# A change to a kernel

A Trainium2 kernel in raw Bass. Each change is traced through the code before it is run; then its result is given, and at the end why.

## The inputs

From the reference program:

~~~python
D_MODEL = 2048
BATCH = 1
SEQ = 256
DEPTH = 1
MEM_LEN = 256
RMS_EPS = 1e-6
DN_HEAD_DIM = 128
DN_WIDTH = D_MODEL // 2
DN_HEADS = DN_WIDTH // DN_HEAD_DIM
DN_CONV = 4
DN_CHUNK = 64
RW_HEAD_DIM = 64
RW_WIDTH = D_MODEL - DN_WIDTH
RW_HEADS = RW_WIDTH // RW_HEAD_DIM
RW_DECAY_LORA = 64
RW_AAA_LORA = 64
RW_GATE_LORA = 128
RW_GN_EPS = 64e-5
DN_COLS = 4 * DN_WIDTH + 2 * DN_HEADS
RW_COLS = 3 * RW_WIDTH + RW_DECAY_LORA + RW_AAA_LORA + RW_GATE_LORA
IN_COLS = DN_COLS + RW_COLS
XA_HEADS = 4
XA_HEAD_DIM = 128
XA_WIDTH = XA_HEADS * XA_HEAD_DIM
FFN_HIDDEN = 4 * D_MODEL
GROUP_WIDTH = 128
HEAD_DIM = 128
D_GMLP = D_MODEL // 4
D_SB = D_MODEL // 4
D_MIX = D_GMLP + D_SB
N_GMLP_GROUPS = D_GMLP // GROUP_WIDTH
N_SB_HEADS = D_SB // HEAD_DIM
N_MIX_GROUPS = D_MIX // GROUP_WIDTH
D_IN = 2 * D_GMLP + 3 * D_SB
SPLIT_POINTS = (D_GMLP, 2 * D_GMLP, 2 * D_GMLP + D_SB, 2 * D_GMLP + 2 * D_SB)
CHUNK = 128
Q_BLOCK = 128
N_GROUPS = 4
EXPERTS_PER_GROUP = 8
TOP_K = 2
def setup_inputs(seed=0):
    out = dict(first_inputs(seed))
    for name, value in second_inputs(seed + 1).items():
        if name != "x":
            out[name + "_2"] = value
    return out
def setup_inputs(seed=0):
    import zlib
    import numpy as np
    out = dict(_drawn_inputs(seed))
    spreads = {}
    factors = {'dn_norm_w': 4.649,
     'rw_w2': 8.0,
     'rw_a2': 3.218,
     'rw_k_k': 5.137,
     'rw_k_a': 4.595,
     'rw_ln_w': 5.496,
     'rw_ln_b': 6.326,
     'xa_norm_w': 8.0,
     'mem_norm_w': 8.0,
     'ffn_norm_w': 2.835,
     'norm1_g_2': 6.053,
     'gm_norm_g_2': 8.0,
     'gm_bs_2': 4.02,
     'q_norm_g_2': 8.0,
     'k_norm_g_2': 8.0,
     'out_norm_g_2': 5.765,
     'norm2_g_2': 4.299,
     'b_group_2': 8.0,
     'b_route_2': 8.0}
    for name, (base, spread) in spreads.items():
        noise = np.random.default_rng([zlib.crc32(name.encode()), seed]).standard_normal(out[name].shape)
        drawn = base * np.exp(spread * noise) if base else spread * noise
        out[name] = jnp.asarray(drawn.astype(out[name].dtype))
    for name, factor in factors.items():
        out[name] = (out[name] * factor).astype(out[name].dtype)
    return out
~~~

## The kernel

This version passes the check below. Parts that the changes do not touch are left out, as marked.

~~~python
from contextlib import ExitStack
import numpy as np
import concourse.bass as bass
from concourse import mybir
F32 = mybir.dt.float32
F32R = mybir.dt.float32r
ALU = mybir.AluOpType
ACT = mybir.ActivationFunctionType
AX = mybir.AxisListType
P = 128
D = 2048
T = 256
TT = T // P
KC = D // P
UNIT_KC = 8
COLS = 512
# ... lines 17 to 20 left out
HALF_E = float(np.exp(-0.5))
DN_HEADS, DN_DIM = 8, 128
DN_TILES = 24
RW_HEADS, RW_DIM = 16, 64
RW_TILES = 8
# ... lines 26 to 33 left out
ROWS = 32
# ... lines 35 to 53 left out
N_COLS = _at
MOE, _at = {}, 0
for _name, _n in (("slot", MOE_SLOTS), ("fold", ROWS), ("steps", 7), ("start", EXPERTS),
                  ("jump", EXPERTS), ("earlier", EXPERTS + 1), ("tile", 1)):
    MOE[_name] = (_at, _n)
    _at += _n
# ... lines 60 to 66 stand in the diff
N_CONST = _at
N_KEPT = CONST["levels"][0]
class Kit:
    def __init__(self, stream):
        self.stream = stream
        self.inv_fresh = True
        self.norm_uses = self.inv_uses = self.turns = self.dve_at = 0
        self.act_n = self.pe_n = self.pieces = self.row_pieces = 0
# ... lines 75 to 78 left out
        self.eng, self.sem, self.n, self.turn, self.per = eng, sem, 0, None, 0
    def step(self, ins):
        ins.then_inc(self.sem, 1)
        self.n += 1
    def value(self):
        return self.n if self.turn is None else self.turn * self.per + self.n
    def settle(self):
        self.eng.wait_ge(self.sem, self.value())
    def loop(self, turn, per):
        self.turn, self.per, self.start = turn, per, self.n
# ... lines 89 to 94 left out
def col(k, name, n=0):
    at, count = COL[name]
    assert n < count
    return k.cols[:, at + n:at + n + 1]
def cols_of(k, name):
    at, count = COL[name]
    return k.cols[:, at:at + count]
def const(k, name):
    at, n = CONST[name]
    return k.consts[:, at:at + n] if at < N_KEPT else k.mixer_consts[:, at - N_KEPT:at - N_KEPT + n]
def bank(k, b):
    return k.psum[:, b, :]
def features(a):
    return a[:].rearrange("p t n -> p (t n)").rearrange("p (c t) -> p c t", t=T)
def norm_turn(nc, k, src, dst, scale, bias=None, sync=None, await_src=None):
    u = k.norm_uses
    k.norm_uses += 1
    with nc.Block(no_gpsimd_drain=True) as block:
        if sync is not None:
            @block.sync
            def _(sp):
                sync(sp)
        @block.scalar
        def _(act):
# ... lines 119 to 124 left out
            if await_src is not None:
                act.wait_ge(k.consts_in, 48)
            act.activation(k.rms[:, 0:TT], k.ssq[:, 0:TT], ACT.Sqrt, bias=k.eps[:, 0:1], scale=1.0 / D)\
               .then_inc(k.norm_rms, 1)
            for b in range(0, 8, 2):
                act.wait_ge(k.norm_mm, 8 * u + b + 1)
                for c in (2 * b, 2 * b + 1):
                    act.activation(dst[:, c, :], bank(k, b)[:, (c % 2) * T:(c % 2) * T + T], ACT.Identity,
                                   scale=scale(c), bias=0.0 if bias is None else bias(c))
        @block.vector
        def _(dve):
            dve.wait_ge(k.norm_rms, u + 1)
            dve.reciprocal(k.rstd[:, 0:TT], k.rms[:, 0:TT]).then_inc(k.norm_diag, 1)
# ... lines 138 to 141 left out
            for b in range(1, 8, 2):
                dve.wait_ge(k.norm_mm, 8 * u + b + 1)
                for c in (2 * b, 2 * b + 1):
                    ps = bank(k, b)[:, (c % 2) * T:(c % 2) * T + T]
# ... lines 146 to 158 left out
def feature_group(k, pe, unit, rhs, tile, tiles=4):
# ... lines 160 to 167 left out
class SplitTiles:
# ... lines 169 to 178 left out
    def split_input(self, nc, u):
        k = self.k
        with nc.Block(no_gpsimd_drain=True) as block:
            @block.scalar
            def _(act):
                for n in range(2):
                    act.activation(self.u_hi[:, 8 * n:8 * n + 8], u[:, 8 * n:8 * n + 8, :], ACT.Copy)\
                       .then_inc(k.act_sem, 1)
            @block.vector
            def _(dve):
                for n in range(2):
                    dve.wait_ge(k.act_sem, k.act_n + n + 1)
# ... lines 191 to 193 left out
    def high(self, act, x, halves, turn=None):
        k, at = self.k, self.at
        for half in halves:
# ... lines 197 to 202 left out
            act.activation(self.w_hi[:, half], self.weights(x, half), ACT.Copy).then_inc(k.piece_high, 1)
    def low(self, dve, x, halves, turn=None):
# ... lines 205 to 210 left out
        k, at = self.k, self.at
# ... lines 212 to 233 left out
        row = 2 * p % UNIT_KC
# ... lines 235 to 237 left out
        with nc.Block(no_gpsimd_drain=True) as block:
            @block.scalar
            def _(act):
                for n in range(2):
                    act.activation(self.x_hi[:, 8 * n:8 * n + 8], x[:, 8 * n:8 * n + 8, :], ACT.Copy)\
                       .then_inc(k.act_sem, 1)
# ... lines 244 to 251 left out
        k, at, n = self.k, self.at, self.PIECES
# ... lines 253 to 268 left out
        k, at, n = self.k, self.at, self.PIECES
# ... lines 270 to 290 left out
def token_group(k, pe, units, lhs, chunks, tile, wait=True):
# ... lines 292 to 296 left out
    for n, (u, row, at_col) in enumerate(units):
# ... lines 298 to 330 left out
    with nc.Block(no_gpsimd_drain=True) as block:
# ... lines 332 to 427 left out
        self.k, self.io, self.sums, self.cols = k, io, sums, cols
# ... lines 429 to 480 left out
    first, _ = STREAM["dn"]
    f0 = k.ft
    with nc.Block(no_gpsimd_drain=True) as block:
# ... lines 484 to 549 left out
    with nc.Block(no_gpsimd_drain=True) as block:
# ... lines 551 to 592 left out
    with nc.Block(no_gpsimd_drain=True) as block:
# ... lines 594 to 611 left out
    with nc.Block(no_gpsimd_drain=True) as block:
        @block.scalar
        def _(act):
            act.activation(k.qk_ssq[:], k.qk_ssq[:], ACT.Sqrt, bias=k.eps[:, 0:1])
# ... lines 616 to 623 left out
    with nc.Block(no_gpsimd_drain=True) as block:
# ... lines 625 to 645 left out
    with nc.Block(no_gpsimd_drain=True) as block:
# ... lines 647 to 662 left out
def deltanet_tile(nc, k, t, v_tm, k_tm, KQ, kT, X, dec, dec_rhs, state, zs, out):
    s = k.dve_steps
    le, gt = const(k, "tri_le"), const(k, "tri_gt")
    with nc.Block(no_gpsimd_drain=True) as block:
        @block.vector
        def _(dve):
            s.eng = dve
            s.step(dve.tensor_tensor(dec_rhs[:], le.unsqueeze(1).broadcast_to([P, 8, P]),
                                     k.g[:, t, :].unsqueeze(2).broadcast_to([P, 8, P]), ALU.mult))
            s.settle()
# ... lines 673 to 682 left out
    with nc.Block(no_gpsimd_drain=True) as block:
        @block.tensor
        def _(pe):
            for b in range(2):
                pe.matmul(bank(k, 4 + b), gt, dec_rhs[:, 4 * b:4 * b + 4, :].rearrange("p h n -> p (h n)"),
                          start=True, stop=True).then_inc(k.pe_sem, 1)
        @block.scalar
        def _(act):
            act.activation(k.egc[:], bank(k, 7)[:, 0:16], ACT.Exp)
            for b in range(2):
                act.wait_ge(k.pe_sem, k.pe_n + b + 1)
                act.activation(dec[:, 4 * b:4 * b + 4, :].rearrange("p h n -> p (h n)"), bank(k, 4 + b), ACT.Exp)
# ... lines 695 to 704 left out
    with nc.Block(no_gpsimd_drain=True) as block:
        @block.vector
        def _(dve):
            s.eng = dve
            for a in range(2):
                s.step(dve.tensor_tensor(X[:, :, a, :], X[:, :, a, :], dec[:], ALU.mult))
            s.settle()
# ... lines 712 to 716 left out
        def _(pe):
            for h in range(8):
                pe.matmul(bank(k, b0 + h // 4)[:, (h % 4) * P:(h % 4 + 1) * P], lhs(h), rhs[:, h, :],
                          start=True, stop=True)
        return _
    two = [k.psum[:, b:b + 2, :].rearrange("p b (h n) -> p (b h) n", n=P) for b in (0, 2, 4, 6)]
    if t:
        with nc.Block(no_gpsimd_drain=True) as block:
            block.tensor(product(lambda h: kT[:, h, t, :], state, 0))
    with nc.Block(no_gpsimd_drain=True) as block:
# ... lines 727 to 738 left out
    with nc.Block(no_gpsimd_drain=True) as block:
        block.tensor(product(lambda h: k.inv_u[:, h, :], R, 2))
    with nc.Block(no_gpsimd_drain=True) as block:
        @block.scalar
        def _(act):
            act.activation(V[:], two[1], ACT.Copy)
    with nc.Block(no_gpsimd_drain=True) as block:
# ... lines 746 to 752 left out
    with nc.Block(no_gpsimd_drain=True) as block:
        @block.scalar
        def _(act):
            if not t:
                act.activation(state[:], two[3], ACT.Copy)
# ... lines 758 to 771 left out
    with nc.Block(no_gpsimd_drain=True) as block:
        @block.scalar
        def _(act):
            act.activation(k.o_ssq[:], k.o_ssq[:], ACT.Sqrt, bias=k.eps[:, 0:1], scale=1.0 / DN_DIM)
    with nc.Block(no_gpsimd_drain=True) as block:
# ... lines 777 to 783 left out
    with nc.Block(no_gpsimd_drain=True) as block:
        @block.tensor
        def _(pe):
            for h in range(8):
                pe.transpose(bank(k, h // 4)[:, (h % 4) * P:(h % 4 + 1) * P], O[:, h, :], const(k, "ident"))
    with nc.Block(no_gpsimd_drain=True) as block:
        @block.vector
        def _(dve):
            s.eng = dve
            s.step(dve.tensor_tensor(out[:, 0:8, t * P:(t + 1) * P], two[0], zs[:, :, t * P:(t + 1) * P], ALU.mult))
            s.settle()
def rwkv_project(nc, k, tiles, u, mix):
    first, _ = STREAM["rw"]
    lora, _ = STREAM["lora"]
    f0 = k.ft
    s = k.dve_steps
    with nc.Block(no_gpsimd_drain=True) as block:
# ... lines 801 to 809 left out
        def _(pe):
# ... lines 811 to 813 left out
            pe.wait_ge(k.loaded[lora % SLOTS], 16 * (lora // SLOTS + 1))
# ... lines 815 to 822 left out
        def _(act):
            with act.Fori(0, 3) as i:
                for m in range(8):
                    tiles.high(act, m, (0, 1), turn=i)
        @block.vector
        def _(dve):
# ... lines 829 to 832 left out
            def shift(ps, less, mu, now, later):
                s.step(dve.tensor_scalar(now, ps[:, 0:T], less, None, ALU.mult))
                s.settle()
                dve.scalar_tensor_tensor(later, ps[:, 0:T - 1], mu, later, ALU.mult, ALU.add).then_inc(k.ft_free, 1)
# ... lines 837 to 848 left out
            for m in range(16, 24):
# ... lines 850 to 852 left out
                shift(bank(k, m % 4), k.one_less_mu[:, m:m + 1], col(k, "mu", m), mix[:, m, :], mix[:, m, 1:T])
                if m < 23:
                    tiles.low(dve, m + 1, (1,))
            for m in range(2):
                dve.wait_ge(k.ft_done, f0 + 24 + m + 1)
                shift(bank(k, m), k.one_less_mu[:, 24 + m:25 + m], col(k, "mu", 24 + m), mix[:, 24 + m, :],
# ... lines 859 to 1000 stand in the diff
    halves, heads = range(2), range(8)
    ts = slice(t * P, (t + 1) * P)
    def rows(h):
        return slice(RW_DIM * (h % 2), RW_DIM * (h % 2) + RW_DIM)
    def own(h):
        return slice(h * RW_DIM, (h + 1) * RW_DIM)
    def pairs(b):
        return bank(k, b)[:, 0:4 * RW_DIM].rearrange("p (h n) -> p h n", n=RW_DIM)
# ... lines 1009 to 1017 left out
    with nc.Block(no_gpsimd_drain=True) as block:
# ... lines 1019 to 1046 left out
    with nc.Block(no_gpsimd_drain=True) as block:
        @block.tensor
        def _(pe):
            for half in halves:
                for h in heads:
                    c, ps = 4 * half + h // 2, pairs(2 * half + h % 2)[:, h // 2, :]
# ... lines 1053 to 1065 left out
            for half in halves:
# ... lines 1067 to 1070 left out
                for h in heads:
                    c, ps = 4 * half + h // 2, pairs(2 * half + h % 2)[:, h // 2, :]
# ... lines 1073 to 1077 left out
            if not t:
                for half in halves:
                    for h in heads:
                        ps = pairs(6 + half)[rows(h), h // 2, :]
# ... lines 1082 to 1091 left out
        def _(act):
            act.wait_ge(k.rw_r, 2 * t + 1)
            for b in range(2):
                act.activation(odd_even(Rs[0], b), pairs(b), ACT.Copy, scale=-1.0).then_inc(k.rw_r_act, 1)
            act.wait_ge(k.rw_u, 2 * t + 1)
            act.activation(Us[0], bank(k, 4), ACT.Copy).then_inc(k.rw_u_act, 1)
            for half in halves:
                act.wait_ge(k.rw_y, 2 * t + half + 1)
                for b in range(2):
                    act.activation(odd_even(ys[half], b), pairs(2 * half + b), ACT.Copy).then_inc(k.rw_y_act, 1)
# ... lines 1102 to 1154 left out
    with nc.Block(no_gpsimd_drain=True) as block:
        @block.sync
        def _(sp):
            with sp.Fori(0, 2) as i:
                for j in range(4):
                    sp.wait_ge(k.tt_done, i * 4 + t0 + 2 * (j // 2 + 1))
                    load_unit(k, sp, i * 4 + first + SLOTS + j, (first + j) % SLOTS)
        @block.tensor
        def _(pe):
            with pe.Fori(0, 2) as i:
                for g in range(2):
                    rows.group(pe, g, turn=i)
        @block.scalar
        def _(act):
            with act.Fori(0, 2) as i:
                for g in range(2):
                    rows.high(act, g, range(8), turn=i)
# ... lines 1172 to 1185 left out
def cross_attention(nc, k, x, scope_sb, mem, h_t, mem_t, mem_in):
# ... lines 1187 to 1194 left out
    with nc.Block(no_gpsimd_drain=True) as block:
        @block.sync
        def _(sp):
            for part, sem, value in (("xk", k.ft_done, f0 + 4), ("xv", k.tt_done, t0 + 2), ("xq", k.ft_done, f0 + 8)):
                for j in range(2):
                    load_next(k, sp, STREAM[part][0] + j, sem, value)
        @block.tensor
        def _(pe):
            feature_group(k, pe, STREAM["xk"][0], mem_t, f0)
            token_group(k, pe, unit_rows(STREAM["xv"][0], KC), mem_t, range(KC), t0)
            feature_group(k, pe, STREAM["xq"][0], h_t, f0 + 4)
        @block.scalar
        def _(act):
            for n in range(8):
                act.wait_ge(k.ft_done, f0 + n + 1)
                act.activation((k_t, q_t)[n // 4][:, n % 4, :], bank(k, n % 4)[:, 0:T], ACT.Copy).then_inc(k.ft_free, 1)
        @block.vector
        def _(dve):
            for n in range(2):
                dve.wait_ge(k.tt_done, t0 + n + 1)
                dve.tensor_copy(v_m[:, n, :], bank(k, 4 + (t0 + n) % 4)).then_inc(k.tt_free, 1)
# ... lines 1216 to 1218 left out
    with nc.Block(no_gpsimd_drain=True) as block:
        @block.tensor
        def _(pe):
            for h in range(XA_HEADS):
                for t in range(TT):
                    mm = pe.matmul(scores[:, h, t, :], q_t[:, h, t * P:(t + 1) * P], k_t[:, h, :], start=True, stop=True)
            mm.then_inc(k.pe_sem, 1)
# ... lines 1226 to 1233 left out
        def _(act):
            act.wait_ge(k.dve_sem, k.dve_steps_before + 2)
            for h in range(XA_HEADS):
                for t in range(TT):
                    act.activation(probs[:, h, t, :], scores[:, h, t, :], ACT.Exp, scale=P ** -0.5,
                                   bias=top[:, h, t:t + 1], accum_out=total[:, h, t:t + 1])
    k.pe_n += 1
    with nc.Block(no_gpsimd_drain=True) as block:
# ... lines 1242 to 1251 left out
    with nc.Block(no_gpsimd_drain=True) as block:
        @block.tensor
        def _(pe):
            for h in range(XA_HEADS):
                for m in range(2):
                    pe.matmul(bank(k, h)[:, 0:T], v_m[:, m, h * P:(h + 1) * P], probs_t[:, h, m, :],
                              start=(m == 0), stop=(m == 1))
    with nc.Block(no_gpsimd_drain=True) as block:
        @block.scalar
        def _(act):
            act.activation(o_t[:], k.psum[:, 0:4, 0:T], ACT.Copy)
    first, t0 = STREAM["xo"][0], k.tt
    with nc.Block(no_gpsimd_drain=True) as block:
        @block.sync
        def _(sp):
            for j in range(2):
                load_next(k, sp, first + j, k.tt_done, t0 + 8)
        @block.tensor
        def _(pe):
            for n in range(4):
                token_group(k, pe, unit_rows(first, 4, per_unit=2, rows_per_chunk=4, at_col=n * COLS), o_t, range(4),
                            t0 + 2 * n)
        @block.vector
        def _(dve):
            for n in range(8):
                dve.wait_ge(k.tt_done, t0 + n + 1)
                at = x[:, n % 2, (n // 2) * COLS:(n // 2 + 1) * COLS]
                dve.tensor_tensor(at, at, bank(k, 4 + (t0 + n) % 4), ALU.add).then_inc(k.tt_free, 1)
# ... lines 1280 to 1283 left out
        self.per = 4 + downs
# ... lines 1285 to 1297 left out
    def at(self, e, per, c=0):
# ... lines 1299 to 1323 left out
def load_weights(two, sp, beside=None):
# ... lines 1325 to 1330 left out
    per, downs = two.per, two.downs
# ... lines 1332 to 1335 left out
    per, downs, before = two.per, two.downs, j - two.parts
    tiles = 8 // downs
# ... lines 1338 to 1357 left out
    f0, t0, at = k.ft, k.tt, two.at
# ... lines 1359 to 1408 left out
        self.taken, self.squared = sem("ffn_taken"), sem("ffn_squared")
# ... lines 1410 to 1455 left out
    with nc.Block(no_gpsimd_drain=True) as block:
        @block.scalar
        def _(act):
            act.activation(u_hi[:], u[:], ACT.Copy).then_inc(k.act_sem, 1)
            act.activation(mod.c_silu[:], cols_of(k, "c"), ACT.Silu)
        @block.vector
        def _(dve):
            dve.wait_ge(k.act_sem, k.act_n + 1)
            dve.tensor_tensor(u_lo[:], u[:], u_hi[:].bitcast(F32), ALU.subtract)
    k.act_n += 1
    order = f.order()
    with nc.Block(no_gpsimd_drain=True) as block:
# ... lines 1468 to 1563 left out
    with nc.Block(no_gpsimd_drain=True) as block:
        @block.sync
        def _(sp):
            sp.dma_start(weight[:], io["final_norm"]).then_inc(k.small_in, 16)
        @block.tensor
        def _(pe):
            for n in range(8):
                pe.matmul(bank(k, n), const(k, "ones"), gates[:, n // 4, n % 4 * COLS:(n % 4 + 1) * COLS], start=True,
                          stop=True).then_inc(k.mod_rows, 1)
# ... lines 1573 to 1596 left out
def second_mixer(nc, k, io, x, h_t, gate, scope_sb, sem):
    s = k.dve_steps
    first, _ = STREAM["w_in_2"]
# ... lines 1600 to 1604 left out
    rows = SplitRows(k, first, lambda n, shape, dtype: split.enter_context(nc.sbuf_tensor(n, shape, dtype)), "in_2")
# ... lines 1606 to 1609 left out
    with nc.Block(no_gpsimd_drain=True) as block:
        @block.sync
        def _(sp):
            sp.dma_start(ws[:], io["gm_ws"]).then_inc(k.small_in, 16)
            sp.dma_start(gm_norm[:], io["gm_norm"]).then_inc(k.small_in, 16)
            for j in range(10):
                load_next(k, sp, first + j, k.tt_done, t0 + 2 * (j // 2 + 1))
        @block.tensor
        def _(pe):
            for g in range(5):
                rows.group(pe, g)
# ... lines 1621 to 1672 left out
    before, out_norm = const(k, "before"), cols_of(k, "out_norm")
# ... lines 1674 to 1678 left out
    squared, y_summed, y_root, y_scaled, y_turned = (sem(f"y2_{n}") for n in ("squared", "summed", "root", "scaled",
                                                                            "turned"))
    def head(a, h):
        return a[:, h].rearrange("p b q -> p (b q)")
    with nc.Block(no_gpsimd_drain=True) as block:
# ... lines 1684 to 1834 left out
    with nc.Block(no_gpsimd_drain=True) as block:
        @block.sync
        def _(sp):
            for j in range(4):
                load_next(k, sp, first + j, k.tt_done, t0 + 2 * (j + 1))
        @block.tensor
        def _(pe):
            for n in range(4):
                token_group(k, pe, unit_rows(first + n, MIX_GROUPS), y_t, range(MIX_GROUPS), t0 + 2 * n)
# ... lines 1844 to 1858 left out
        self.const = sb("sorting", [P, N_MOE])
        self.slot = sb("slot_of", [P, TT, 2])
        self.weight = sb("weight_of", [P, TT, 2])
        self.row = sb("row_of", [P, TT, 2], dtype=mybir.dt.int32)
        self.spare_of, self.filled = (sb(n, [P, 1], dtype=mybir.dt.int32) for n in ("spare_of", "spare_filled"))
    def of(self, name):
        at, n = MOE[name]
# ... lines 1866 to 1871 left out
    one, p_group = scope_sb("route_one", [P, TT, 1]), scope_sb("p_group", [P, TT])
# ... lines 1873 to 1879 left out
    both, any_of = scope_sb("both", [P, TT, 2, EXPERTS]), scope_sb("any_of", [P, TT, EXPERTS])
    over, tiles = scope_sb("over", [P, 7]), scope_sb("tiles", [P, 1])
    wide = scope_sb("tiles_wide", [P, P])
    passed, at = scope_sb("passed", [P, EXPERTS]), scope_sb("expert_at", [P, 1])
# ... lines 1884 to 1886 left out
    with nc.Block(no_gpsimd_drain=True) as block:
        @block.sync
        def _(sp):
            sp.dma_start(w[:], io["w_route"]).then_inc(k.small_in, 16)
            sp.dma_start(b[:], io["b_route"]).then_inc(k.small_in, 16)
            sp.dma_start(sorting.const[:], io["sorting"]).then_inc(k.small_in, 16)
# ... lines 1893 to 1901 left out
        def _(act):
            for t in range(TT):
                act.activation(xn_hi[:, t, :], x[:, t, :], ACT.Copy, scale=k.rstd[:, t:t + 1]).then_inc(k.act_sem, 1)
        @block.vector
        def _(dve):
            for t in range(TT):
                dve.wait_ge(k.act_sem, k.act_n + t + 1)
                dve.scalar_tensor_tensor(xn_lo[:, t, :], x[:, t, :], k.rstd[:, t:t + 1], xn_hi[:, t, :].bitcast(F32),
                                         ALU.mult, ALU.subtract)
# ... lines 1911 to 1921 left out
    with nc.Block(no_gpsimd_drain=True) as block:
# ... lines 1923 to 2012 left out
        def _(act):
            act.wait_ge(k.moe_chosen, 1)
            act.activation(w1[:], w1[:], ACT.Exp).then_inc(k.act_sem, 1)
            for t in range(TT):
                act.activation(e4[:, t, :], e4[:, t, :], ACT.Exp, accum_out=total[:, t:t + 1]).then_inc(k.act_sem, 1)
# ... lines 2018 to 2056 left out
def experts(nc, k, io, e, x, xn_hi, xn_lo, sorting, scale, shift, gate_rows):
# ... lines 2058 to 2069 left out
    with nc.Block(no_gpsimd_drain=True) as block:
# ... lines 2071 to 2086 left out
        def _(pe):
            def gather(piece, chunks=range(4)):
# ... lines 2089 to 2093 left out
                for c in chunks:
                    own = slice((4 * g + c) * P, (4 * g + c + 1) * P)
# ... lines 2096 to 2164 left out
        def _(act):
            def spread(piece):
# ... lines 2167 to 2170 left out
                for c in range(4):
                    n = 4 * g + c
                    act.activation(e.x_t[:, quad % 2, n, :], gathers(piece)[:, c, :], ACT.Identity, scale=scale(n),
                                   bias=shift(n)).then_inc(e.x_act, 1)
# ... lines 2175 to 2179 left out
            def part(tile):
# ... lines 2181 to 2183 left out
                act.activation(e.part[:, tile % 2], summed(tile), ACT.Copy).then_inc(e.parts, 1)
# ... lines 2185 to 2206 left out
        def _(dve):
            s.eng = dve
            def places(quad):
                if quad >= 2:
                    dve.wait_ge(e.gathered, 4 * (quad - 1))
                own = sorting.of("slot")[:, quad * P:(quad + 1) * P]
# ... lines 2213 to 2262 left out
    with nc.Block(no_gpsimd_drain=True) as block:
# ... lines 2264 to 2285 left out
        def _(sp):
            for t in range(TT):
                sp.wait_ge(k.out_ready, t + 1)
                sp.dma_start(io["out"][t * P:(t + 1) * P, :], x[:, t, :]).then_inc(k.out_written, 16)
            sp.wait_ge(k.out_written, 16 * TT)
def program(nc, io):
    k = Kit(io["stream"])
    with ExitStack() as ctx:
        def sb(name, shape, scope=ctx, dtype=F32, side=None):
            return scope.enter_context(nc.sbuf_tensor(name, shape, dtype, side=side))
        def kept(name, shape, dtype=F32):
            return sb(name, shape, dtype=dtype, side="right")
        def sem(name):
            return ctx.enter_context(nc.semaphore(name))
        k.norm_ssq, k.norm_rms, k.norm_diag, k.norm_mm = \
            sem("norm_ssq"), sem("norm_rms"), sem("norm_diag"), sem("norm_mm")
        k.ft_done, k.ft_free, k.tt_done, k.tt_free = \
            sem("ft_done"), sem("ft_free"), sem("tt_done"), sem("tt_free")
        k.turned, k.turn_taken, k.gates_ready, k.inv_masked = \
# ... lines 2305 to 2317 stand in the diff
        k.rw_r = sem("rw_r")
        k.rw_r_act = sem("rw_r_act")
        k.rw_r_dve = sem("rw_r_dve")
        k.rw_u = sem("rw_u")
        k.rw_u_act = sem("rw_u_act")
        k.rw_u_dve = sem("rw_u_dve")
# ... lines 2324 to 2335 left out
        k.psum = ctx.enter_context(nc.psum_tensor("psum", [P, 8, 512], F32))
# ... lines 2337 to 2341 left out
        k.eps, k.one = kept("eps", [P, 1]), kept("one", [P, 1])
# ... lines 2343 to 2345 left out
        def begin(sp):
            sp.dma_start(k.consts[:], io["consts"][:, 0:N_KEPT]).then_inc(k.consts_in, 16)
            sp.dma_start(k.mixer_consts[:], io["consts"][:, N_KEPT:]).then_inc(k.consts_in, 16)
            sp.dma_start(k.cols[:], io["cols"]).then_inc(k.consts_in, 16)
# ... lines 2350 to 2353 left out
            sp.wait_ge(k.consts_in, 48)
        with nc.Block(no_gpsimd_drain=True) as block:
            @block.vector
            def _(dve):
                dve.memset(k.eps[:], EPS)
                dve.memset(k.one[:], 1.0)
# ... lines 2360 to 2367 left out
        with ExitStack() as mixer:
            k.mixer_consts = sb("mixer_consts", [P, N_CONST - N_KEPT], mixer, side="right")
            mixed = sb("mixed", [P, 16, T], mixer)
            u = sb("u", [P, KC, T], mixer)
            norm_turn(nc, k, x, u, lambda c: col(k, "mix_norm", c), sync=begin, await_src=k.x_in)
            with ExitStack() as dn:
                qkvz = sb("qkvz", [P, 32, T], dn)
                w_gate = sb("w_gate", [P, KC, 16], dn)
                with nc.Block(no_gpsimd_drain=True) as block:
                    @block.sync
                    def _(sp):
                        sp.dma_start(w_gate[:], io["w_gate"]).then_inc(k.small_in, 16)
                        sp.wait_ge(k.small_in, 16)
# ... lines 2381 to 2401 left out
            with ExitStack() as rw:
                mix = sb("rw_mix", [P, 26, T], rw)
# ... lines 2404 to 2408 left out
                AR = sb("rw_ar", [P, RW_TILES, TT, 2, P], rw)
                sig = sb("rw_sig", [P, TT, 1024], rw)
                neg, a_b, gate = (sb(n, [P, RW_TILES, T], rw) for n in ("rw_neg", "rw_ab", "rw_gate"))
# ... lines 2412 to 2414 left out
                tanh = sb("rw_tanh", [P, T], rw)
                k.tanh = tanh[:]
                lora = AR[:].rearrange("p c t a n -> p (c t a n)")[:, 0:3072].rearrange("p (a n) -> p a n", a=3)
                with nc.Block(no_gpsimd_drain=True) as block:
                    @block.sync
                    def _(sp):
                        sp.dma_start(lora, io["lora"]).then_inc(k.small_in, 16)
                    @block.vector
# ... lines 2423 to 2429 stand in the diff
                def squares(a):
                    return a.rearrange("p (h n) -> p h n", n=P)
                Xs = [mix[:, 0:8, :].rearrange("p h (a n) -> p h a n", a=2), blocks(scratch_slots[0][:, 0:HALF])]
                v_tm = sig
                turn_blocks(nc, k, [([mix[:, 16 + 4 * g + c, t * P:(t + 1) * P] for c in range(4)],
                                     v_tm[:, t, 512 * g:512 * g + 512].rearrange("p (c n) -> p c n", n=P))
                                    for t in range(TT) for g in range(2)])
                Ys = [mix[:, 16:24, :].rearrange("p h (a n) -> p h a n", a=2), blocks(scratch_slots[0][:, HALF:])]
# ... lines 2438 to 2453 left out
                    def _(sp):
                        for unit in range(STREAM["w_out"][0] + 2, STREAM["w_out"][0] + SLOTS):
                            load_unit(k, sp, unit, unit % SLOTS)
# ... lines 2457 to 2464 left out
                def _(sp):
                    for t in range(TT):
                        sp.dma_start(mem[:, t, :], io["mem"][t * P:(t + 1) * P, :]).then_inc(k.mem_in[t], 16)
# ... lines 2468 to 2496 left out
        with nc.Block(no_gpsimd_drain=True) as block:
            @block.vector
            def _(dve):
                for strip in range(4):
                    own = slice(ROWS * strip, ROWS * strip + ROWS)
                    dve.tensor_copy(gate_rows[own], shared[own, 1, strip * COLS:(strip + 1) * COLS])
# ... lines 2503 to 2514 left out
def lay_out(a):
# ... lines 2516 to 2537 left out
    cols = {
# ... lines 2539 to 2547 left out
        "dn_gate": np.concatenate([np.broadcast_to(a["dn_a_log"][0], (P, 8)),
                                   np.broadcast_to(a["dn_dt_bias"][0], (P, 8))], 1),
    }
    cols = np.concatenate([cols[n] for n in COL], 1)
    m, j = np.arange(P)[:, None], np.arange(P)[None, :]
    levels, n = [], j[:, 0:64]
    for level in range(6):
        s = 1 << level
        levels.append((n // s % 2 == 1) & (m % 64 // s % 2 == 0) & (m % 64 // (2 * s) == n // (2 * s)))
# ... lines 2557 to 2563 stand in the diff
    }
    consts = np.concatenate([np.asarray(consts[n], np.float32) for n in CONST], 1)
    lora = np.zeros((P, 3, 1024), np.float32)
    lora[0:64, 0], lora[64, 0] = a["rw_w2"][0], a["rw_w0"][0]
    lora[64:128, 1], lora[:, 2] = a["rw_a2"][0], a["rw_g2"][0]
    moe_up = np.concatenate([a["w_gate_2"][0], a["w_up_2"][0]], 2)
# ... lines 2570 to 2578 left out
        "earlier": m < np.arange(EXPERTS + 1), "tile": m,
# ... lines 2580 to 2597 left out
def kernel(**inputs):
# ... lines 2599 to 2606 left out
    io["rows"] = nc.dram_tensor("expert_rows", (MOE_SLOTS, D), F32).ap()
# ... lines 2608 to 2610 left out
~~~

## The check

Each version is built for the chip and then run in the instruction-level simulator with its race detector on. The run must end, and the outputs must be finite and agree with the reference within bounds. A version can fail by a data race, a semaphore race, a deadlock, NaN or inf, wrong values, a read of memory that it has not written, or a refusal by the build. The simulator fills memory that was never written with NaN and refuses most reads of bytes that still belong to an earlier tile.

## Change 1, to the kernel above

~~~diff
--- before.py
+++ after.py
@@ -60,7 +60,7 @@
 N_MOE = _at
 CONST, _at = {}, 0
 for _name, _n in (("ident", P), ("ones", P), ("tri_le", P), ("tri_gt", P), ("before", TT * T), ("index", PER_GROUP),
-                  ("levels", 6 * 64), ("block_ident", 64), ("strict_incl", 2 * P), ("head_ones", P), ("g_incl", P), ("g_excl", P),
+                  ("levels", 6 * 64), ("block_ident", 64), ("strict_incl", 2 * P), ("head_ones", P), ("head_strip", 32), ("strip_heads", P), ("g_excl", P), ("g_incl", P),
                   ("g_pre", 1), ("g_post", 1)):
     CONST[_name] = (_at, _n)
     _at += _n
@@ -859,142 +859,157 @@
                       mix[:, 24 + m, 1:T])
     k.ft += 26
     k.pieces += 24
-def rwkv_prepare(nc, k, mix, lora, AR, sig, neg, a, gate, kk, scratch, out):
+def two_tiles(x, b):
+    return x[:, 2 * b:2 * b + 2, :].rearrange("p c t -> p (c t)")
+def rwkv_prepare(nc, k, mix, lora, AR, sig, neg, a, gate, kk, scratch, out, sem):
     s = k.dve_steps
     r, kv, v = mix[:, 0:8, :], mix[:, 8:16, :], mix[:, 16:24, :]
-    th = k.tanh
-    with nc.Block(no_gpsimd_drain=True) as block:
-        @block.sync
-        def _(sp):
-            sp.wait_ge(k.small_in, 32)
+    th, tiles, banks, halves = k.tanh, range(8), range(4), range(2)
+    tanh_rows, opened = sem("rp_tanh_rows"), sem("rp_opened")
+    rate_mm, rate_taken, decay_mm, decay_taken = (sem(f"rp_{n}") for n in ("rate_mm", "rate_taken", "decay_mm",
+                                                                          "decay_taken"))
+    squared, heads_mm, root, inverse = (sem(f"rp_{n}") for n in ("squared", "heads_mm", "root", "inverse"))
+    spread_mm, spread_taken = sem("rp_spread_mm"), sem("rp_spread_taken")
+    norms = two_tiles(scratch, 0)
+    gate_mm, gate_taken, bonus, bonus_mm, bonus_taken = (sem(f"rp_{n}") for n in ("gate_mm", "gate_taken", "bonus",
+                                                                                 "bonus_mm", "bonus_taken"))
+    cumulated, decayed, carry_mm = sem("rp_cumulated"), sem("rp_decayed"), sem("rp_carry_mm")
+    def two(x, b):
+        return two_tiles(x, b)
+    def four(x, n):
+        return x[:, 4 * n:4 * n + 4, :].rearrange("p c t -> p (c t)")
+    with nc.Block(no_gpsimd_drain=True) as block:
+        @block.tensor
+        def _(pe):
+            pe.wait_ge(k.small_in, 32)
+            for c in tiles:
+                mm = pe.matmul(bank(k, 4 + c // 2)[:, (c % 2) * T:(c % 2) * T + T], lora[64:128, 1, c * P:(c + 1) * P],
+                               mix[64:128, 24, :], start=True, stop=True)
+                if c % 2:
+                    mm.then_inc(rate_mm, 1)
+            pe.wait_ge(tanh_rows, 2)
+            for t in range(TT):
+                for n in range(2):
+                    pe.matmul(bank(k, 2 * t + n), th[0:65, t * P:(t + 1) * P], lora[0:65, 0, n * 512:(n + 1) * 512],
+                              start=True, stop=True).then_inc(decay_mm, 1)
+            pe.wait_ge(rate_taken, 2)
+            pe.wait_ge(squared, 1)
+            for c in tiles:
+                q = c % 4
+                mm = pe.matmul(bank(k, 4)[32 * q:32 * q + 32, c // 4 * T:c // 4 * T + T], const(k, "head_strip"),
+                               scratch[:, c, :], start=True, stop=True)
+            mm.then_inc(heads_mm, 1)
+            pe.wait_ge(opened, 1)
+            for c in tiles:
+                pe.wait_ge(decay_taken, c // 4 + 1)
+                mm = pe.matmul(bank(k, c // 2)[:, (c % 2) * T:(c % 2) * T + T], lora[:, 2, c * P:(c + 1) * P], mix[:, 25, :],
+                               start=True, stop=True)
+                if c % 2:
+                    mm.then_inc(gate_mm, 1)
+            pe.wait_ge(inverse, 1)
+            for c in tiles:
+                q = c % 4
+                pe.wait_ge(rate_taken, c + 1)
+                mm = pe.matmul(bank(k, 4 + c // 2)[:, (c % 2) * T:(c % 2) * T + T],
+                               const(k, "strip_heads")[32 * q:32 * q + 32, :],
+                               norms[32 * q:32 * q + 32, c // 4 * T:c // 4 * T + T], start=True, stop=True)
+                if c % 2:
+                    mm.then_inc(spread_mm, 1)
+            excl = CONST["g_excl"][0] - N_KEPT
+            def cumulate(c):
+                for t in range(TT):
+                    mm = pe.matmul(bank(k, c)[:, t * T:(t + 1) * T], sig[:, t, c * P:(c + 1) * P],
+                                   k.mixer_consts[:, excl:excl + T], start=True, stop=True)
+                mm.then_inc(cumulated, 1)
+            for c in range(4):
+                pe.wait_ge(gate_taken, c // 2 + 1)
+                cumulate(c)
+            for b in banks:
+                pe.wait_ge(spread_taken, b + 1)
+                pe.wait_ge(bonus, 2 * b + 2)
+                pe.matmul(bank(k, 4 + b), const(k, "head_ones"), two(out, b), start=True, stop=True).then_inc(bonus_mm, 1)
+            for c in range(4, 8):
+                pe.wait_ge(bonus_taken, c - 3)
+                cumulate(c)
+            pe.wait_ge(decayed, 2)
+            for c in tiles:
+                pe.matmul(bank(k, 0)[:, c:c + 1], sig[:, 0, c * P:(c + 1) * P], const(k, "g_post"), start=True, stop=False)
+                mm = pe.matmul(bank(k, 0)[:, c:c + 1], sig[:, 1, c * P:(c + 1) * P], const(k, "g_pre"), start=False, stop=True)
+            mm.then_inc(carry_mm, 1)
         @block.scalar
         def _(act):
-            act.activation(th[0:64, :], mix[0:64, 24, :], ACT.Tanh)
-            act.activation(mix[:, 25, :], mix[:, 25, :], ACT.Sigmoid)
+            act.activation(th[0:64, :], mix[0:64, 24, :], ACT.Tanh).then_inc(tanh_rows, 1)
+            act.activation(mix[:, 25, :], mix[:, 25, :], ACT.Sigmoid).then_inc(opened, 1)
+            for c in tiles:
+                act.wait_ge(rate_mm, c // 2 + 1)
+                act.activation(a[:, c, :], bank(k, 4 + c // 2)[:, (c % 2) * T:(c % 2) * T + T], ACT.Sigmoid,
+                               bias=col(k, "a0", c)).then_inc(rate_taken, 1)
+            for t in range(TT):
+                act.wait_ge(decay_mm, 2 * t + 2)
+                act.activation(sig[:, t, :], k.psum[:, 2 * t:2 * t + 2, :].rearrange("p b n -> p (b n)"), ACT.Sigmoid)\
+                   .then_inc(decay_taken, 1)
+            act.wait_ge(heads_mm, 1)
+            act.activation(norms, bank(k, 4), ACT.Sqrt).then_inc(root, 1)
+            for n in halves:
+                act.wait_ge(gate_mm, 2 * n + 2)
+                act.activation(four(gate, n), k.psum[:, 2 * n:2 * n + 2, :].rearrange("p b n -> p (b n)"), ACT.Copy)\
+                   .then_inc(gate_taken, 1)
+            for c in tiles:
+                act.wait_ge(cumulated, c + 1)
+                ps = bank(k, c).rearrange("p (t a n) -> p t a n", t=TT, a=2)
+                act.activation(AR[:, c], ps, ACT.Exp, scale=-HALF_E).then_inc(decayed, 1)
+                act.activation(neg[:, c, :].rearrange("p (t n) -> p t n", t=TT), ps[:, :, 1, :], ACT.Exp, scale=HALF_E)\
+                   .then_inc(decayed, 1)
+            act.wait_ge(carry_mm, 1)
+            act.activation(k.carry[:], bank(k, 0)[:, 0:8], ACT.Exp, scale=-HALF_E)
         @block.vector
         def _(dve):
             s.eng = dve
-            s.step(dve.memset(th[64:65, :], 1.0))
-            for c in range(8):
+            dve.memset(th[64:65, :], 1.0).then_inc(tanh_rows, 1)
+            for c in tiles:
                 s.step(dve.tensor_scalar(kk[:, c, :], kv[:, c, :], col(k, "k_k", c), None, ALU.mult))
             s.settle()
-            s.step(dve.tensor_tensor(scratch[:], kk[:], kk[:], ALU.mult))
-            s.settle()
-    with nc.Block(no_gpsimd_drain=True) as block:
-        @block.tensor
-        def _(pe):
-            for t in range(TT):
-                for n in range(2):
-                    pe.matmul(bank(k, 2 * t + n), th[0:65, t * P:(t + 1) * P], lora[0:65, 0, n * 512:(n + 1) * 512],
-                              start=True, stop=True)
-            for c in range(8):
-                pe.matmul(bank(k, 4 + c // 2)[:, (c % 2) * T:(c % 2) * T + T], lora[64:128, 1, c * P:(c + 1) * P],
-                          mix[64:128, 24, :], start=True, stop=True)
-    with nc.Block(no_gpsimd_drain=True) as block:
-        @block.scalar
-        def _(act):
-            act.activation(sig[:].rearrange("p t n -> p (t n)"),
-                           k.psum[:, 0:4, :].rearrange("p b n -> p (b n)"), ACT.Sigmoid).then_inc(k.act_sem, 1)
-            for c in range(8):
-                act.activation(a[:, c, :], bank(k, 4 + c // 2)[:, (c % 2) * T:(c % 2) * T + T], ACT.Sigmoid,
-                               bias=col(k, "a0", c))
-        @block.tensor
-        def _(pe):
-            pe.wait_ge(k.act_sem, k.act_n + 1)
-            for c in range(8):
-                pe.matmul(bank(k, c // 2)[:, (c % 2) * T:(c % 2) * T + T], lora[:, 2, c * P:(c + 1) * P], mix[:, 25, :],
-                          start=True, stop=True)
-    k.act_n += 1
-    with nc.Block(no_gpsimd_drain=True) as block:
-        @block.tensor
-        def _(pe):
-            for b in range(4):
-                pe.matmul(bank(k, 4 + b), const(k, "head_ones"),
-                          scratch[:, 2 * b:2 * b + 2, :].rearrange("p c t -> p (c t)"), start=True, stop=True)
-        @block.vector
-        def _(dve):
-            s.eng = dve
-            s.step(dve.tensor_copy(gate[:].rearrange("p c t -> p (c t)"),
-                                   k.psum[:, 0:4, :].rearrange("p b n -> p (b n)")))
-            for c in range(8):
+            dve.tensor_tensor(scratch[:], kk[:], kk[:], ALU.mult).then_inc(squared, 1)
+            for c in tiles:
+                dve.wait_ge(rate_taken, c + 1)
                 s.step(dve.tensor_scalar(out[:, c, :], a[:, c, :], col(k, "k_a", c), k.one_less_ka[:, c:c + 1],
                                          ALU.mult, ALU.add))
             s.settle()
             s.step(dve.tensor_tensor(kv, kv, out, ALU.mult))
-            s.settle()
-    with nc.Block(no_gpsimd_drain=True) as block:
-        @block.scalar
-        def _(act):
-            act.activation(scratch[:].rearrange("p c t -> p (c t)"), k.psum[:, 4:8, :].rearrange("p b n -> p (b n)"),
-                           ACT.Sqrt)
-    with nc.Block(no_gpsimd_drain=True) as block:
-        @block.vector
-        def _(dve):
-            s.eng = dve
-            s.step(dve.tensor_scalar(scratch[:], scratch[:], 1e-12, None, ALU.max))
-            s.settle()
-            s.step(dve.reciprocal(scratch[:], scratch[:]))
-            s.settle()
-            s.step(dve.tensor_tensor(kk[:], kk[:], scratch[:], ALU.mult))
-            s.settle()
+            dve.wait_ge(root, 1)
+            s.step(dve.tensor_scalar(norms, norms, 1e-12, None, ALU.max))
+            s.settle()
+            dve.reciprocal(norms, norms).then_inc(inverse, 1)
+            s.settle()
+            for c in tiles:
+                dve.scalar_tensor_tensor(out[:, c, :], r[:, c, :], col(k, "r_k", c), kv[:, c, :], ALU.mult, ALU.mult)\
+                   .then_inc(bonus, 1)
+            for b in banks:
+                dve.wait_ge(spread_mm, b + 1)
+                dve.tensor_tensor(two(kk, b), two(kk, b), bank(k, 4 + b), ALU.mult).then_inc(spread_taken, 1)
+            dve.wait_ge(spread_taken, 4)
             s.step(dve.tensor_tensor(a[:], a[:], kk[:], ALU.mult))
-            for c in range(8):
-                s.step(dve.scalar_tensor_tensor(scratch[:, c, :], r[:, c, :], col(k, "r_k", c), kv[:, c, :],
-                                                ALU.mult, ALU.mult))
-            s.settle()
-        @block.tensor
-        def _(pe):
-            for c in range(8):
-                for t in range(TT):
-                    pe.matmul(bank(k, c)[:, t * T:(t + 1) * T], sig[:, t, c * P:(c + 1) * P],
-                              k.mixer_consts[:, CONST["g_incl"][0] - N_KEPT:CONST["g_incl"][0] - N_KEPT + T], start=True, stop=True)
-    with nc.Block(no_gpsimd_drain=True) as block:
-        @block.scalar
-        def _(act):
-            for c in range(8):
-                ps = bank(k, c).rearrange("p (t a n) -> p t a n", t=TT, a=2)
-                act.activation(AR[:, c, :, 0, :], ps[:, :, 1, :], ACT.Exp, scale=-HALF_E)
-                act.activation(AR[:, c, :, 1, :], ps[:, :, 0, :], ACT.Exp, scale=-HALF_E)
-                act.activation(neg[:, c, :].rearrange("p (t n) -> p t n", t=TT), ps[:, :, 0, :], ACT.Exp, scale=HALF_E)
-    with nc.Block(no_gpsimd_drain=True) as block:
-        @block.tensor
-        def _(pe):
-            for b in range(4):
-                pe.matmul(bank(k, b), const(k, "head_ones"),
-                          scratch[:, 2 * b:2 * b + 2, :].rearrange("p c t -> p (c t)"), start=True, stop=True)
-            for c in range(8):
-                pe.matmul(bank(k, 4)[:, c:c + 1], sig[:, 0, c * P:(c + 1) * P], const(k, "g_post"),
-                          start=True, stop=False)
-                pe.matmul(bank(k, 4)[:, c:c + 1], sig[:, 1, c * P:(c + 1) * P], const(k, "g_pre"),
-                          start=False, stop=True)
-        @block.vector
-        def _(dve):
-            s.eng = dve
-            def cut(x):
-                return x.rearrange("p c (t n) -> p c t n", t=TT)
-            for t in range(TT):
-                s.step(dve.tensor_tensor(AR[:, :, t, 0, :], AR[:, :, t, 0, :], cut(kk)[:, :, t, :], ALU.mult))
-                s.step(dve.tensor_tensor(AR[:, :, t, 1, :], AR[:, :, t, 1, :], cut(r)[:, :, t, :], ALU.mult))
-            s.step(dve.tensor_tensor(a[:], a[:], neg[:], ALU.mult))
-            s.step(dve.tensor_tensor(kv, kv, neg[:], ALU.mult))
-            s.settle()
-    with nc.Block(no_gpsimd_drain=True) as block:
-        @block.scalar
-        def _(act):
-            act.activation(k.carry[:], bank(k, 4)[:, 0:8], ACT.Exp, scale=-HALF_E)
-        @block.vector
-        def _(dve):
-            s.eng = dve
-            for b in range(4):
-                s.step(dve.tensor_tensor(out[:, 2 * b:2 * b + 2, :].rearrange("p c t -> p (c t)"), bank(k, b),
-                                         v[:, 2 * b:2 * b + 2, :].rearrange("p c t -> p (c t)"), ALU.mult))
-            s.settle()
-            for c in range(8):
+            for b in banks:
+                dve.wait_ge(bonus_mm, b + 1)
+                dve.tensor_tensor(two(out, b), bank(k, 4 + b), two(v, b), ALU.mult).then_inc(bonus_taken, 1)
+            dve.wait_ge(bonus_taken, 4)
+            dve.wait_ge(gate_taken, 2)
+            for c in tiles:
                 s.step(dve.scalar_tensor_tensor(out[:, c, :], out[:, c, :], col(k, "ln_b", c), gate[:, c, :],
                                                 ALU.add, ALU.mult))
             s.settle()
-            for c in range(8):
+            for c in tiles:
                 s.step(dve.tensor_scalar(gate[:, c, :], gate[:, c, :], col(k, "ln_w", c), None, ALU.mult))
+            s.settle()
+            def cut(x, b):
+                return x[:, 2 * b:2 * b + 2, :].rearrange("p c (t n) -> p c t n", t=TT)
+            for b in banks:
+                dve.wait_ge(decayed, 4 * b + 4)
+                own = slice(2 * b, 2 * b + 2)
+                s.step(dve.tensor_tensor(AR[:, own, :, 0, :], AR[:, own, :, 0, :], cut(kk, b), ALU.mult))
+                s.step(dve.tensor_tensor(AR[:, own, :, 1, :], AR[:, own, :, 1, :], cut(r, b), ALU.mult))
+                s.step(dve.tensor_tensor(two(a, b), two(a, b), two(neg, b), ALU.mult))
+                s.step(dve.tensor_tensor(two(kv, b), two(kv, b), two(neg, b), ALU.mult))
             s.settle()
 def rwkv_round(nc, k, t, Xs, Ys, AR, B, K, v_tm, b_tms, k_tms, groups, Rs, Us, ys, tmps, state, gate, out):
     s = k.dve_steps
@@ -2305,13 +2320,13 @@
             sem("turned"), sem("turn_taken"), sem("gates_ready"), sem("inv_masked")
         k.inv_first, k.inv_second, k.inv_taken, k.dve_sem = \
             sem("inv_first"), sem("inv_second"), sem("inv_taken"), sem("dve_sem")
-        k.act_sem, k.pe_sem, k.pool_sem, k.consts_in = \
-            sem("act_sem"), sem("pe_sem"), sem("pool_sem"), sem("consts_in")
+        k.act_sem, k.pe_sem, k.consts_in = \
+            sem("act_sem"), sem("pe_sem"), sem("consts_in")
         k.out_ready, k.out_written, k.small_in = \
             sem("out_ready"), sem("out_written"), sem("small_in")
         k.row_high, k.row_low, k.row_used = sem("row_high"), sem("row_low"), sem("row_used")
-        k.moe_chosen, k.moe_counted, k.moe_tiles, k.moe_laid = \
-            sem("moe_chosen"), sem("moe_counted"), sem("moe_tiles"), sem("moe_laid")
+        k.moe_chosen, k.moe_counted, k.moe_tiles = \
+            sem("moe_chosen"), sem("moe_counted"), sem("moe_tiles")
         k.mod_rows = sem("mod_rows")
         k.piece_high, k.piece_low, k.piece_used = sem("piece_high"), sem("piece_low"), sem("piece_used")
         k.rw_quad = sem("rw_quad")
@@ -2423,7 +2438,7 @@
                     def _(dve):
                         dve.memset(k.gn_eps[:], RW_GN_EPS)
                 kk, scratch = u[:, 0:8, :], u[:, 8:16, :]
-                rwkv_prepare(nc, k, mix, lora, AR, sig, neg, a_b, gate, kk, scratch, mixed[:, 8:16, :])
+                rwkv_prepare(nc, k, mix, lora, AR, sig, neg, a_b, gate, kk, scratch, mixed[:, 8:16, :], sem)
                 scratch_slots = [k.ring[:, (STREAM["w_out"][0] + n) % SLOTS].rearrange("p k n -> p (k n)") for n in (2, 3)]
                 def blocks(a):
                     return a.rearrange("p (h a n) -> p h a n", a=2, n=P)
@@ -2557,7 +2572,7 @@
     mid = m < P // 2
     consts = {
         "ident": m == j, "ones": m >= 0 * j, "tri_le": m <= j, "tri_gt": m > j, "levels": np.concatenate(levels, 1), "block_ident": m % 64 == n,
-        "strict_incl": np.concatenate([m < j, m <= j], 1), "head_ones": m // RW_DIM == j // RW_DIM,
+        "strict_incl": np.concatenate([m < j, m <= j], 1), "head_ones": m // RW_DIM == j // RW_DIM, "head_strip": m // RW_DIM == j[:, 0:32] // 16, "strip_heads": m % 32 == 16 * (j // RW_DIM),
         "g_incl": (m <= j) * 1.0 - mid, "g_excl": (m < j) * 1.0 - mid, "g_pre": mid, "g_post": ~mid,
         "before": np.concatenate([m + P * b < np.arange(T)[None, :] for b in range(TT)], 1),
         "index": np.broadcast_to(np.arange(PER_GROUP) - 99.0, (P, PER_GROUP)),
~~~

### Trace

1. The hunks in order.
- CONST: adds `head_strip` (32 columns) and `strip_heads` (128), and places `g_excl` before `g_incl`. `mixer_consts` grows 640 bytes per partition.
- `rwkv_prepare`: seven blocks become one. It touches banks 0-7, `scratch`, `kk`, `out`, `a`, `gate`, `sig`, `AR`, `neg`, `kv` and `k.carry`, with twenty `rp_` semaphores. `act_sem` and `k.act_n` are no longer used in it.
- Semaphores: `pool_sem` and `moe_laid` are removed.
- The call passes `sem`.
- `lay_out` fills the two new constants.

2. Are the new constants right? `head_strip` is `m // 64 == j[:, 0:32] // 16`, shape [128, 32]: output rows 0-15 of a strip sum head 0 and rows 16-31 sum head 1. `strip_heads` is `m % 32 == 16 * (j // 64)`: columns 0-63 pick row 32q and columns 64-127 pick row 32q+16. The DMA `io["consts"][:, N_KEPT:]` carries both, in CONST order. Product c uses strip q = c % 4 and columns `c // 4 * T` both when writing and when reading, so the values agree.

3. Does swapping g_excl and g_incl match its readers? `excl:excl + T` covers g_excl and then g_incl. `ps` therefore has a=0 exclusive and a=1 inclusive. `AR[:, c]` wants exclusive at 0 and inclusive at 1, as before, and `neg` reads `ps[:, :, 1, :]`, inclusive. Consistent.

4. Opening of the block. PE waits `small_in` 32 before reading `lora`. Rate products write banks 4-7, two per bank, with `rate_mm` reaching 4. `tanh_rows` gets one increment from ACT and one from DVE, and the wait is for 2, the total, so neither can stand in for the other. Decay products write banks 0-3 and `decay_mm` reaches 4. ACT reads pairs of banks at 2 and 4. Bank and column indices match those of the removed code.

5. `lora` aliases the first 3072 of AR's 4096 columns. Can ACT overwrite it early? AR c=0 is written after `cumulated` 1, and ACT has already waited `gate_mm` 4, `decay_mm` 4 and `rate_mm` 4. These cover every lora read.

6. Head sums. PE waits `rate_taken` 2 (bank 4 read out for c=0,1) and `squared` 1. Eight products write `bank(k, 4)[32q:32q+32, c//4*T ...]`; for c=0, 3, 7 these are rows 0-31 columns 0-255, rows 96-127 columns 0-255, rows 96-127 columns 256-511. All 128 rows by 512 columns are written. c=4 has start=True in c=0's quadrant: the Trainium skill's PSUM page says that clears bits and not data, and c=0 is finished. Contraction is 128 rows throughout, so these differ only in column tile. The same page allows column tiles to share a bank.

7. `norms` is `scratch[:, 0:2]`. ACT writes it after `heads_mm`, the last product reading `scratch`. DVE waits `root`, takes the max, settles, then the reciprocal increments `inverse`; PE waits for that. The RAW chain is closed.

8. The spread products, by hand. The output is `bank(k, 4 + c // 2)[:, (c % 2) * T ...]`, stationary `strip_heads[32q:32q+32, :]`, moving `norms[32q:32q+32, ...]`:
- c=0: rows 0-31, bank 4, columns 0-255, all 128 output partitions.
- c=1: rows 32-63, bank 4, columns 256-511, all 128 output partitions.
- c=2: rows 64-95, bank 5; c=3: rows 96-127, bank 5.
- c=7: rows 96-127, bank 7, beside c=6 on rows 64-95.
Each pair has two row tiles of 32 rows writing one bank in the same four quadrants.

9. Does anything separate c=0 from c=1? The only wait between them is `pe.wait_ge(rate_taken, c + 1)`. `inverse` follows `root`, and ACT reached that Sqrt after all eight rate activations, so `rate_taken` is already 8 and the wait passes at once. It concerns ACT, not the first product. The increment sits on odd c only.

10. Does queue order suffice? MATMULs start and complete in program order, but the TensorE page measures row tiles starting about 4 ns apart and running concurrently. A 256-column product at 2.4 GHz streams for about 107 ns, so c=0 and c=1 overlap. The PSUM page says different row tiles cannot access one bank at the same time, that software must synchronise them, and that two such writes into one bank × quadrant raise PSUM_COLLISION. Disjoint columns do not help. The tiling recipe likewise gives each row tile a separate bank.

11. Comparison with printed code: `rwkv_round` uses `rows(h)` halves of 64 and picks `pairs(2 * half + h % 2)`, a bank chosen by parity; the lines naming its operands are left out. That fits row tiles kept in distinct banks, though it proves nothing alone. In this function the rate products all take rows 64-127, so they share a single row tile. Only the spread breaks the separation.

12. Remaining bank traffic. Gate: c=0..3 wait `decay_taken` 1 and use banks 0,1; c=4..7 wait 2 and use banks 2,3. Cumulate 0,1 wait `gate_taken` 1 and 2,3 wait 2. Bonus b waits `spread_taken` b+1 and `bonus` 2b+2, finally 4 and 8. Cumulate 4..7 wait `bonus_taken` 1..4. Carry uses bank 0 after `decayed` 2, both ACT reads of c=0. Different engines never overlap in a bank.

13. Vector dependencies. `kk` is rewritten after `spread_mm`, which follows `squared`. `a * kk` follows `spread_taken` 4. `kv` is settled before the bonus; its rewrite by `neg` follows `bonus_mm` 4, hence `bonus` 8. `out` is rewritten per b after the product that reads it. The last loop waits `decayed` 4, 8, 12, 16, exactly two per c. `gate` waits `gate_taken` 2. No data gap appears.

14. Can it stall? ACT's order is Tanh, Sigmoid, rate, decay, root, gate, decays, carry. PE's is rate, decay, heads, gate, spread, cumulate, bonus, cumulate, carry. DVE needs `root` before `inverse`, and `gate_taken` and `bonus_mm` before `decayed`. Each wait is met by earlier work, so there is no cycle.

15. Removed names: no printed line still uses `pool_sem` or `moe_laid`. The old block's `act_sem` increment left together with its `k.act_n += 1`, so later waits stay aligned. Total space and semaphore count cannot be formed from printed lines.

16. Weighing: values, handshakes and aliases hold. The one fault is the spread pair c=0, c=1: row tiles 0 and 32 in bank 4, same quadrants, with no completion wait between them, repeated in banks 5, 6 and 7. The issue order makes it structural rather than a rare schedule. The forecast is a PSUM bank conflict reported as a race; the doubt is whether the check models conflicts inside TensorE.

Verdict before the run: it fails with a data race (chance of passing: 24 in 100).

### Result

The version failed with a data race.

~~~text
PsumBankConflict: PSUM bank conflict (core 0): PE WRITE(psum) and the earlier PE WRITE(psum) both use PSUM bank 4, partitions 0-31, and nothing orders them: the earlier instruction is PE instruction #3549 and engine PE is only synchronized with PE instructions through #3540. PSUM collision: two Tensor Engine matmuls from different row tiles (stationary operands at SBUF partitions 0 and 32, tiling mode 32x128) write the same PSUM bank quadrant (partitions 0-127 and 0-127) without ordering. The PE array runs different row tiles of one tiling mode concurrently; on trn2 this is NRT error 1004 (PSUM_COLLISION) at 4 or more fp32 columns per matmul and silently wrong sums at 1-2 columns.
Prior Instruction I-5037 :  PE Matmult wait:S[rp_rate_taken]>=1 out=[dt.float32@psum_set+2048:[[4096, 128], [1, 256]]] in=[dt.float32@u_set+2048:[[4096, 32], [1, 256]], dt.float32@mixer_consts_set+864:[[1250, 32], [1, 128]]] start_tensor_calc=True stop_tensor_calc=True tile_size=(32, 128) tile_position=(0, 0) 
Current Instruction I-5039 :  PE Matmult wait:S[rp_rate_taken]>=2 out=[dt.float32@psum_set+2304:[[4096, 128], [1, 256]]] in=[dt.float32@u_set+133120:[[4096, 32], [1, 256]], dt.float32@mixer_consts_set+40864:[[1250, 32], [1, 128]]] start_tensor_calc=True stop_tensor_calc=True tile_size=(32, 128) tile_position=(32, 0)  update:S[rp_spread_mm]++1
~~~

## Trying a fix

Steps 8 to 10 found it: I-5037 and I-5039 are spread products c=0 and c=1, row tiles 0 and 32 in bank 4. A repair must order them or give each bank one row tile; strip `c // 2` does the latter for all four banks without waits.

~~~diff
--- before.py
+++ after.py
@@ -896,6 +896,6 @@
             pe.wait_ge(squared, 1)
             for c in tiles:
-                q = c % 4
-                mm = pe.matmul(bank(k, 4)[32 * q:32 * q + 32, c // 4 * T:c // 4 * T + T], const(k, "head_strip"),
+                q = c // 2
+                mm = pe.matmul(bank(k, 4)[32 * q:32 * q + 32, (c % 2) * T:(c % 2) * T + T], const(k, "head_strip"),
                                scratch[:, c, :], start=True, stop=True)
             mm.then_inc(heads_mm, 1)
@@ -909,9 +909,9 @@
             pe.wait_ge(inverse, 1)
             for c in tiles:
-                q = c % 4
+                q = c // 2
                 pe.wait_ge(rate_taken, c + 1)
                 mm = pe.matmul(bank(k, 4 + c // 2)[:, (c % 2) * T:(c % 2) * T + T],
                                const(k, "strip_heads")[32 * q:32 * q + 32, :],
-                               norms[32 * q:32 * q + 32, c // 4 * T:c // 4 * T + T], start=True, stop=True)
+                               norms[32 * q:32 * q + 32, (c % 2) * T:(c % 2) * T + T], start=True, stop=True)
                 if c % 2:
                     mm.then_inc(spread_mm, 1)
~~~

Products 2q and 2q+1 now read strip q and write only bank 4+q, so no bank receives two row tiles. The head sums use the same strip and column half, still filling 128 rows by 512 columns, so the values agree. No count, wait or allocation changes. The remaining risk is a later fault that the stopped run never reached, such as a semaphore race or a name removed in left-out lines; passing is likely. Chance of passing: 85 in 100.

The patched version passed the check.

The run confirms that one row tile per bank among the spread products clears the conflict and that the values agree; the patched version was not run on a chip. It cures the fault without an added wait and keeps the single block and the smaller head sums. The hunks were only run together. The forecast lists "a name removed in left-out lines" as a fault not yet reached, but the failing version had already been built whole before it was simulated.

## Why change 1 failed

The Trainium skill's PSUM page gives the deciding rule: matmuls from different row tiles of one tiling mode must not write one PSUM bank × quadrant at the same time, and software must order them.

Before the change the head sums went through `head_ones` over all 128 contraction rows, so the head sums put no two row tiles into one bank.

A chip would meet the fault too: the same page reports error 1004 for such writes at four or more fp32 columns, and these have 256.

The trace in hindsight. Steps 8 to 10 decided the case and hold. Step 1 is false where it says "seven blocks become one": the removed code has nine `nc.Block` openings. Nothing rested on that count. Step 11 leaned partly on left-out operand lines of `rwkv_round`, and said so. The result settles step 16's doubt whether the check models conflicts inside TensorE: it does. The patched version, which keeps all the waits, raised no error over the handshakes of steps 12 to 14 in the simulator.

To carry over. When matmuls are cut to fewer contraction rows at different start partitions, list row tile, bank and quadrant for each, and check that different row tiles of one tiling mode sharing a bank × quadrant are ordered by a wait, direct or through other engines, on the earlier matmul's completion, or by an explicit drain.
